# A change to a kernel

A Trainium2 kernel in raw Bass. Each change is traced through the code before it is run; then its result is given, and at the end why.

## The inputs

From the reference program:

~~~python
D_MODEL = 1024
BATCH = 1
SEQ = 512
DEPTH = 2
A_GROUPS = 8
A_GROUP_DIM = 64
A_WIDTH = A_GROUPS * A_GROUP_DIM
A_CHUNK = 128
B_HEADS = 8
B_HEAD_DIM = 64
B_WIDTH = B_HEADS * B_HEAD_DIM
B_BRANCHES = ((128, 1), (512, 4), (2048, 16))
B_BLOCK = 128
C_HEADS = 4
C_DK = 128
C_DV = 256
C_GATE_RANK = 16
C_TAU = 16.0
C_CHUNK = 64
D_FF = 2816
CONV_W = 3
EPS = 1e-6
NEG = -1e30
N_EVEN = (DEPTH + 1) // 2
N_ODD = DEPTH // 2
EVEN_IN = 2 * A_WIDTH + 3 * B_WIDTH
ODD_IN = 2 * C_HEADS * C_DK + 2 * C_HEADS * C_DV + C_GATE_RANK
N_HEADS_ATTN = 8
HEAD_DIM = 64
N_KV_GROUPS = 2
HEADS_PER_GROUP = N_HEADS_ATTN // N_KV_GROUPS
D_ATTN = N_HEADS_ATTN * HEAD_DIM
D_KV = N_KV_GROUPS * HEAD_DIM
D_CONV = D_MODEL - D_ATTN
CONV_WIDTH = 3
CMP_BLOCK = 32
CMP_STRIDE = 16
CMP_OVERLAP = CMP_BLOCK // CMP_STRIDE
CMP_HIDDEN = 256
SEL_BLOCK = 64
SEL_RATIO = SEL_BLOCK // CMP_STRIDE
N_SELECT = 16
WINDOW = 512
Q_BLOCK = 128
ROPE_THETA = 500000.0
ROPE_DIM = HEAD_DIM // 4
NEG_INF = -1e30
def setup_inputs(seed=0):
    out = dict(first_inputs(seed))
    for name, value in second_inputs(seed + 1).items():
        if name != "x":
            out[name + "_2"] = value
    return out
def setup_inputs(seed=0):
    import zlib
    import numpy as np
    out = dict(_drawn_inputs(seed))
    spreads = {}
    factors = {'ev_a_ln_b': 8.0,
     'ev_q_g': 5.195,
     'ev_k_g': 4.489,
     'ffn_conv_b': 4.357,
     'cmp_pe_k_2': 8.0,
     'cmp_pe_v_2': 2.941,
     'ffn2_norm_post_2': 2.714}
    for name, (base, spread) in spreads.items():
        noise = np.random.default_rng([zlib.crc32(name.encode()), seed]).standard_normal(out[name].shape)
        drawn = base * np.exp(spread * noise) if base else spread * noise
        out[name] = __import__('jax').numpy.asarray(drawn.astype(out[name].dtype))
    for name, factor in factors.items():
        out[name] = (out[name] * factor).astype(out[name].dtype)
    return out
~~~

## The kernel

This version passes the check below. Parts that the changes do not touch are left out, as marked.

~~~python
from contextlib import ExitStack
import numpy as np
import concourse.bass as bass
from concourse import mybir
F32 = mybir.dt.float32
F32R = mybir.dt.float32r
I32 = mybir.dt.int32
ALU = mybir.AluOpType
ACT = mybir.ActivationFunctionType
AX = mybir.AxisListType
P = 128
T = 512
D = 1024
KT = D // P
FF = 2816
FT = FF // P
# ... lines 17 to 22 left out
RING = 4
AHEAD = 2
PARTS = 4
# ... lines 26 to 31 stand in the diff
    at = 0
    for name, n in (("norm", N_NORMS * 8), ("post", N_POST * 8), ("lng", 4), ("lnb", 4), ("qkg", 2),
                    ("fcw", 2 * FT * 3), ("fcb", 2 * FT), ("ba", 4), ("hg", 2), ("cw", 2 * 12),
# ... lines 35 to 47 left out
class Count:
# ... lines 49 to 53 left out
    def __call__(self, sem, k=1):
# ... lines 55 to 57 left out
    def skip(self, sem, k=1):
        self.n[id(sem)] = self.n.get(id(sem), 0) + k
    def loop(self, eng, trips, body):
        before, marks = dict(self.n), (self.chunk, self.group)
# ... lines 62 to 71 left out
class Nowhere:
# ... lines 73 to 75 left out
    tensor_copy = reciprocal = memset = matmul = transpose = dma_start = copy_predicated = _self
# ... lines 77 to 83 left out
class Core:
    def __init__(self, nc, ctx):
        self.nc = nc
        def at(name, shape, offset, dt=F32, parts=P):
            t = nc.alloc_sbuf_tensor_at(name, [parts, *shape], dt, offset=offset)
            n = -(-int(np.prod(shape)) * 4 // 32) * 32
            return t, offset + n
# ... lines 91 to 93 left out
        self.h_hi, o = at("h_hi", [KT, T], HH, F32R)
        HL = o
        self.h_lo, o = at("h_lo", [KT, T], HL, F32R)
# ... lines 97 to 100 left out
        RAW = o
        self.stage, o = at("stage", [RING, CHUNK], RAW)
# ... lines 103 to 111 stand in the diff
        self.gate, o = at("gate", [2, T + 2], o)
        self.par, o = at("par", [PCOLS], o)
# ... lines 114 to 119 stand in the diff
        self.one = self.ones[:, 0:1]
        assert o <= nc.sbuf_usable_end, (o, nc.sbuf_usable_end)
        self.y, _ = at("y", [KT, T], HH)
        M1, M2 = MH + 8 * T * 4, ML + 8 * T * 4
        self.ev_qk, _ = at("ev_qk", [8, T], M1)
        self.ev_u, _ = at("ev_u", [4, T], M1 + 16384)
        self.ev_mask, _ = at("ev_mask", [T], M1 + 24576)
        self.tri, _ = at("tri", [P], M1 + 26624)
        self.ev_vx, _ = at("ev_vx", [TT, 512], M2)
        self.ev_bs, _ = at("ev_bs", [4, P], M2 + 8192)
        self.ev_vtok, _ = at("ev_vtok", [TT, 512], M2 + 16384)
        self.ev_ws, _ = at("ev_ws", [8, P], M2 + 24576)
        self.ev_mix, _ = at("ev_mix", [4, T], ML + 8192)
        self.ev_p = [at(f"ev_p{i}", [2, T], o)[0] for i, o in enumerate((M2, M2 + 4096, M2 + 10240))]
        self.ev_pT, _ = at("ev_pT", [2, 2, T], HL)
        self.od_q, _ = at("od_q", [4, T], M1)
        self.od_k, _ = at("od_k", [4, T], M1 + 8192)
        self.od_b, _ = at("od_b", [T], M1 + 16384)
        self.od_e1, _ = at("od_e1", [T], M1 + 18432)
        self.od_e2, _ = at("od_e2", [T], M1 + 20480)
        self.od_e3, _ = at("od_e3", [T], M1 + 22528)
        self.od_s0, _ = at("od_s0", [4, CW], M1 + 24576)
        self.od_vtok, _ = at("od_vtok", [TT, 1024], M2)
        self.od_at, _ = at("od_at", [TT, P], M2 + 18432)
        self.od_ga, _ = at("od_ga", [T], M2 + 20480)
        self.od_reset, _ = at("od_reset", [T], M2 + 22528)
        self.od_wa, _ = at("od_wa", [512], M2 + 24576)
        self.od_mask, _ = at("od_mask", [P], M2 + 26624, I32)
        self.od_decays, _ = at("od_decays", [4, 8], M2 + 27648)
        self.od_kstoks, _ = at("od_kstoks", [4, T], ML + 8192)
        self.od_s1, _ = at("od_s1", [3, CW], MH + 12288)
        self.od_t1, _ = at("od_t1", [T], ML)
        self.od_t2, _ = at("od_t2", [T], ML + 2048)
        self.od_r, _ = at("od_r", [8, T], MH)
        self.b_q, _ = at("b_q", [4, T], M1)
        self.b_qr, _ = at("b_qr", [4, T], M1 + 8192)
        self.b_flat, _ = at("b_flat", [1024], M1 + 12288)
        self.b_u = [at("b_u0", [2, T], M1 + 20480)[0], at("b_u1", [2, T], ML + 8192)[0]]
        self.b_vbd, _ = at("b_vbd", [2, 4, HD], M1 + 16384)
        self.b_pcT, _ = at("b_pcT", [2, T], M1 + 18432)
        self.b_amask, _ = at("b_amask", [T], MH + 4160)
        self.b_den, _ = at("b_den", [4, 4], M1 + 24064)
        self.b_nmax, _ = at("b_nmax", [4, 4], M1 + 24128)
        self.b_cst, _ = at("b_cst", [2, 16], M1 + 24192)
        self.b_k, _ = at("b_k", [2, T], M1 + 24576)
        self.b_cmask0, _ = at("b_cmask0", [TT, 4, 32], M1 + 24576)
        self.b_r, _ = at("b_r", [2, 2, T], M2)
        self.b_a_hi, _ = at("b_a_hi", [2, 16 * 64], M2 + 8192, F32R)
        self.b_a_lo, _ = at("b_a_lo", [2, 16 * 64], M2 + 16384, F32R)
        self.b_p, _ = at("b_p", [3, 2, T], M2)
        self.b_pT, _ = at("b_pT", [2, 2, T], M2 + 12288)
        self.b_oT, _ = at("b_oT", [4, T], M2 + 20480)
        self.b_w2k, _ = at("b_w2k", [2, P], M2 + 24576)
        self.b_w2v, _ = at("b_w2v", [2, HD], M2 + 25600)
        self.b_hT, _ = at("b_hT", [2, 2, 4, 32], M2 + 26112)
        self.b_kc, _ = at("b_kc", [32], M2 + 28160)
        self.b_va, _ = at("b_va", [2, TT, 2, HD], MH)
        self.b_cos, _ = at("b_cos", [T], MH + 4160)
        self.b_g, _ = at("b_g", [TT, 24], MH + 6208)
        self.b_identr, _ = at("b_identr", [P], MH + 7104, F32R)
        self.b_valid, _ = at("b_valid", [1], MH + 7616)
        self.b_sin, _ = at("b_sin", [T], MH + 8192)
        self.b_ang, _ = at("b_ang", [T], MH + 10240)
        self.b_pos, _ = at("b_pos", [T], MH + 12288, I32)
        self.b_turn, _ = at("b_turn", [P], MH + 14336)
        self.b_y, _ = at("b_y", [4, T], ML)
        self.b_kv, _ = at("b_kv", [2, T], ML + 8192)
        self.b_h = [at("b_h0", [CW], ML + 12288)[0], at("b_h1", [CW], ML + 15360)[0]]
        self.b_cmask, _ = at("b_cmask", [TT, 4, 32], ML + 13312, F32R)
# ... lines 189 to 193 left out
        def sem(name):
            return ctx.enter_context(nc.semaphore(name))
# ... lines 196 to 201 left out
        self.ones_loaded = sem("ones_loaded")
# ... lines 203 to 209 left out
        self.chunk_done = sem("chunk_done")
        self.group_taken = sem("group_taken")
        self.h_hi_done = sem("h_hi_done")
        self.h_lo_done = sem("h_lo_done")
        self.x_ready = sem("x_ready")
# ... lines 215 to 220 stand in the diff
        self.score_masked = sem("score_masked")
        self.exp_ready = sem("exp_ready")
# ... lines 223 to 317 left out
        self.spread_ready = sem("spread_ready")
        self.rstd_copied = sem("rstd_copied")
# ... lines 320 to 340 left out
def chunk_products(pe, n, c, acc, hi, lo, nk, k0=0, start=True, stop=True, wait_k=None, mt=2, at={}):
    s = n.chunk % RING
    if n.chunk > 0:
        pe.wait_ge(c.w_lo_done, n(c.w_lo_done))
    for k in range(nk):
        if n.chunk == 0 and k % 2 == 0:
            pe.wait_ge(c.part_lo, k // 2 + 1)
        if k in at:
            at[k]()
        if wait_k is not None:
            pe.wait_ge(wait_k, n(wait_k))
        for m in range(mt):
            w = (c.w_hi[:, s, k, m * P:(m + 1) * P], c.w_lo[:, s, k, m * P:(m + 1) * P])
            r = (hi[:, k0 + k, :], lo[:, k0 + k, :])
            for j, (a, b) in enumerate(((1, 0), (0, 1), (0, 0))):
                last = pe.matmul(acc[:, m, :], w[a], r[b], start=start and k == 0 and j == 0,
                                 stop=stop and k == nk - 1 and j == 2)
    last.then_inc(c.chunk_done, 1)
    n.chunk += 1
def token_products(pe, n, c, acc, at={}):
    s = n.chunk % RING
    pe.wait_ge(c.w_lo_done, n(c.w_lo_done))
    for k in range(KT):
        if k in at:
            at[k]()
        for t in range(TT):
            out = acc[:, t // 2, t % 2 * CW:(t % 2 + 1) * CW]
            r = slice(t * P, (t + 1) * P)
            for j, (x, w) in enumerate(((c.h_hi, c.w_lo), (c.h_lo, c.w_hi), (c.h_hi, c.w_hi))):
# ... lines 370 to 382 left out
def extra_slot(n, c):
    n.group += 1
    n.flip += 1
    n.skip(c.group_taken)
    return c.mp[1]
def slot_after_extra(pe, n, c):
    pe.wait_ge(c.group_taken, n(c.group_taken, 0))
    n.skip(c.group_taken)
    n.group += 1
    return c.ps[n.slot(-1)]
def token_sums(pe, bank, ones, src, start, stop):
    for i in range(TT):
        last = pe.matmul(bank[:, i:i + 1], src[:, i * P:(i + 1) * P], ones[:, 0:1],
                         start=start and i == 0, stop=stop and i == TT - 1)
    return last
def sum_squares(pe, n, c):
# ... lines 399 to 404 stand in the diff
    return last
def spread(pe, n, c):
    pe.wait_ge(c.rstd_ready, n(c.rstd_ready))
    spread_columns(pe, c, c.m[1], c.col[:, 0:4]).then_inc(c.spread_ready, 1)
def norm_hooks(pe, n, c):
    return {1: lambda: sum_squares(pe, n, c), 3: lambda: spread(pe, n, c)}
def first_pair(pe, n, c, accs):
    slots = [n.chunk % RING, (n.chunk + 1) % RING]
# ... lines 413 to 419 stand in the diff
                w = (c.w_hi[:, slots[j], k, m * P:(m + 1) * P], c.w_lo[:, slots[j], k, m * P:(m + 1) * P])
                pe.matmul(accs[j][:, m, :], w[1], c.h_hi[:, k, :], start=k == 0, stop=False)
                pe.matmul(accs[j][:, m, :], w[0], c.h_hi[:, k, :], start=False, stop=False)
        pe.wait_ge(c.h_lo_done, n(c.h_lo_done))
        for j in range(2):
            for m in range(2):
                last = pe.matmul(accs[j][:, m, :], c.w_hi[:, slots[j], k, m * P:(m + 1) * P], c.h_lo[:, k, :],
# ... lines 427 to 430 left out
def first_chunk(pe, n, c, acc):
    s = n.chunk % RING
    pe.wait_ge(c.w_lo_done, n(c.w_lo_done))
    for k in range(KT):
        pe.wait_ge(c.h_hi_done, n(c.h_hi_done))
        for m in range(2):
            w = (c.w_hi[:, s, k, m * P:(m + 1) * P], c.w_lo[:, s, k, m * P:(m + 1) * P])
            pe.matmul(acc[:, m, :], w[1], c.h_hi[:, k, :], start=k == 0, stop=False)
            pe.matmul(acc[:, m, :], w[0], c.h_hi[:, k, :], start=False, stop=False)
        pe.wait_ge(c.h_lo_done, n(c.h_lo_done))
        for m in range(2):
            last = pe.matmul(acc[:, m, :], c.w_hi[:, s, k, m * P:(m + 1) * P], c.h_lo[:, k, :],
# ... lines 443 to 459 left out
def keep_busy(pe, c, k):
    for _ in range(k):
        pe.matmul(c.m[3][:, 0:P], c.ident[:, :], c.ones[:, :], start=True, stop=True)
def first_sums(pe, n, c):
    pe.wait_ge(c.p_total, n(c.p_total))
    token_sums(pe, c.m[0], c.ones, c.acc[:, 0, :], True, False)
def last_sums(pe, n, c):
    pe.wait_ge(c.p_sqb, n(c.p_sqb, 4))
    token_sums(pe, c.m[0], c.ones, c.sq[:, 1, :], False, True).then_inc(c.ssq_ready, 1)
    keep_busy(pe, c, 3)
    spread(pe, n, c)
# ... lines 471 to 477 stand in the diff
            chunk_products(e, n, c, group_slot(e, n, c), c.h_hi, c.h_lo, KT)
    n.loop(pe, 4, lambda e, i: (pair(e, 2 * i), pair(e, 2 * i + 1)))
    pair(pe, FPAIRS - 1)
def ffn_down_tensor(pe, n, c, post):
    c.result_slot[post] = n.slot()
    for g in range(4):
        acc = group_slot(pe, n, c)
        for j, nk in enumerate(DOWN_K):
# ... lines 486 to 489 left out
            else:
                chunk_products(pe, n, c, acc, c.hid_hi, c.hid_lo, nk, 8 * j, j == 0, j == 2)
    if post is not None:
        last_sums(pe, n, c)
def out_tensor(pe, n, c):
    def two_groups(e, i):
        for _ in range(2):
            chunk_products(e, n, c, group_slot(e, n, c), c.hid_hi, c.hid_lo, KT)
    chunk_products(pe, n, c, group_slot(pe, n, c), c.hid_hi, c.hid_lo, KT, wait_k=c.hid_lo_done)
    chunk_products(pe, n, c, group_slot(pe, n, c), c.hid_hi, c.hid_lo, KT)
    chunk_products(pe, n, c, group_slot(pe, n, c), c.hid_hi, c.hid_lo, KT)
    chunk_products(pe, n, c, group_slot(pe, n, c), c.hid_hi, c.hid_lo, KT)
def split_next(act, n, c):
    s = n.chunk % RING
    act.wait_ge(c.w_loaded[s], n(c.w_loaded[s], 16))
    act.activation(c.w_hi[:, s, :, :].rearrange("p k n -> p (k n)"), c.stage[:, s, :], ACT.Copy)\
        .then_inc(c.w_hi_done, 1)
    n.chunk += 1
def norm_std(act, n, c):
    act.wait_ge(c.ssq_ready, n(c.ssq_ready))
    act.activation(c.col[:, 0:4], c.m[0][:, 0:4], ACT.Sqrt, bias=c.eps, scale=1.0 / D).then_inc(c.std_ready, 1)
def norm_copy(act, n, c):
    n.skip(c.acc_ready, 2)
# ... lines 513 to 518 stand in the diff
    for j in range(2):
        col = PC["norm"] + norm * 8
        act.activation(tile(c.h_hi, 2 * m + j), tile(c.x, 2 * m + j), ACT.Copy,
                       scale=c.par[:, bass.ds(col + 2 * m + j, 1)]).then_inc(c.h_hi_done, 1)
    act.wait_ge(c.acc_ready, n(c.acc_ready))
    carry(act, c, True)
    act.activation(c.sq[:, :, :], two(c.x, m), ACT.Square).then_inc(c.sq_ready, 1)
def ffn_in_scalar(act, n, c, conv):
    def pair(e, i, last=False):
        e.wait_ge(c.gate_ready, n(c.gate_ready))
        if conv is not None:
            for j in range(2):
                f = 2 * i + j
                col = PC["fcw"] + conv * FT * 3
                e.activation(c.sq[:, j, :], c.gate[:, j, 0:T], ACT.Identity,
                             bias=c.par[:, bass.ds(PC["fcb"] + conv * FT + f, 1)],
                             scale=c.par[:, bass.ds(col + f, 1)]).then_inc(c.conv_tap, 1)
# ... lines 536 to 541 left out
        n.skip(c.group_taken, 2)
        e.wait_ge(c.val_ready, n(c.val_ready))
        e.activation(two(c.hid_hi, i), c.val[:, :, :], ACT.Copy).then_inc(c.hid_hi_done, 1)
        if not last:
# ... lines 546 to 552 stand in the diff
    if post is None:
        for m in range(4):
            for _ in range(chunks):
# ... lines 556 to 558 left out
    for m in range(4):
        for _ in range(chunks):
            split_next(act, n, c)
        acc = c.ps[(c.result_slot[post] + m) % 2]
# ... lines 563 to 570 left out
        else:
# ... lines 572 to 574 left out
            act.activation(c.col[:, 4:5], c.eps, ACT.Sqrt)
            act.wait_ge(c.chunk_done, n.chunk - AHEAD)
            act.activation(c.sq[:, 1, :], acc[:, 1, :], ACT.Square).then_inc(c.p_sqb, 1)
    n.skip(c.group_taken, 4)
    norm_std(act, n, c)
    n.skip(c.spread_ready)
    if norm is None:
        return
    for k in range(KT):
        act.wait_ge(c.x_ready, n(c.x_ready))
        col = PC["norm"] + norm * 8 + k
        act.activation(c.h_hi[:, k, :], c.x[:, k, :], ACT.Copy, scale=c.par[:, col:col + 1])\
# ... lines 587 to 591 left out
        if k == 7:
            act.wait_ge(c.acc_ready, n(c.acc_ready, 2))
            act.activation(c.sq[:, :, :], two(c.x, 3), ACT.Square).then_inc(c.sq_ready, 1)
    n.skip(c.acc_ready, 2)
# ... lines 596 to 601 stand in the diff
    dve.wait_ge(c.rstd_copied, n(c.rstd_copied))
def add_squares(dve, n, c):
    dve.wait_ge(c.sq_ready, n(c.sq_ready))
    dve.wait_ge(c.acc_ready, n(c.acc_ready))
    dve.tensor_tensor(c.acc[:, :, :], c.acc[:, :, :], c.sq[:, :, :], ALU.add)\
        .then_inc(c.acc_ready, 1)
# ... lines 608 to 613 stand in the diff
    if j >= 2:
        dve.wait_ge(c.acc_ready, n(c.acc_ready, 2))
    dve.tensor_tensor(c.acc[:, :, :], c.acc[:, :, :], (c.sq, c.val, c.sq)[j - 1][:, :, :], ALU.add)\
        .then_inc(c.acc_ready, (2, 2, 1)[j - 1])
def clear_squares(dve, n, c):
    dve.memset(c.acc[:, :, :], 0.0).then_inc(c.acc_ready, 1)
def next_h_vector(dve, n, c, m, norm):
    col = PC["norm"] + norm * 8
    for j in range(2):
        dve.wait_ge(c.h_hi_done, n(c.h_hi_done))
        dve.scalar_tensor_tensor(
            tile(c.h_lo, 2 * m + j), tile(c.x, 2 * m + j), c.par[:, bass.ds(col + 2 * m + j, 1)],
            tile(c.h_hi, 2 * m + j).bitcast(F32), ALU.mult, ALU.subtract).then_inc(c.h_lo_done, 1)
    add_squares(dve, n, c)
def ffn_in_vector(dve, n, c, conv):
    rstd = over_tiles(c.rstd[:, :])
    def pair(e, i, extra=False):
        e.wait_ge(c.chunk_done, n(c.chunk_done))
        e.tensor_tensor(c.gate[:, :, 2:], c.ps[n.slot()][:, :, :], rstd, ALU.mult)\
# ... lines 633 to 635 left out
        if conv is not None:
            e.memset(c.gate[:, :, 0:2], 0.0).then_inc(c.gate_ready, 1)
            for j in range(2):
                e.wait_ge(c.conv_tap, n(c.conv_tap))
                for k in (1, 2):
# ... lines 641 to 643 left out
                    e.scalar_tensor_tensor(c.sq[:, j, :], c.gate[:, j, k:k + T],
                                           c.par[:, bass.ds(col + 2 * i + j, 1)], c.sq[:, j, :],
                                           ALU.mult, ALU.add).then_inc(c.conv_sum, 1)
                n.skip(c.conv_sum)
# ... lines 648 to 650 left out
        e.tensor_tensor(c.val[:, :, :], (c.mp[1] if extra else c.ps[n.slot()])[:, :, :], rstd, ALU.mult)\
# ... lines 652 to 657 left out
            .then_inc(c.val_ready, 1)
        e.wait_ge(c.val_ready, n(c.val_ready))
# ... lines 660 to 666 stand in the diff
    if post is None:
        clear_squares(dve, n, c)
        for m in range(4):
            n.skip(c.chunk_done, chunks - 1)
            dve.wait_ge(c.chunk_done, n(c.chunk_done))
            acc = c.ps[n.slot()]
            n.group += 1
# ... lines 674 to 680 stand in the diff
        return dve.tensor_scalar(c.y[:, 2 * m + b, :], acc[:, b, :], c.par[:, col:col + 1], None, ALU.mult)
    for m in range(4):
        acc = c.ps[n.slot()]
        n.group += 1
        n.skip(c.chunk_done, chunks - 1)
        if m < 3:
# ... lines 687 to 690 left out
            n.skip(c.p_sqa)
            if m >= 1:
                if m == 2:
                    dve.wait_ge(c.p_add, n(c.p_add))
                dve.tensor_tensor(c.acc[:, :, :], c.acc[:, :, :], c.sq[:, :, :], ALU.add).then_inc(c.p_add, 1)
        else:
            dve.wait_ge(c.p_add, n(c.p_add))
            dve.tensor_tensor(c.acc[:, 0, :], c.acc[:, 0, :], c.acc[:, 1, :], ALU.add).then_inc(c.nsa_step, 1)
            dve.wait_ge(c.nsa_step, n(c.nsa_step))
            dve.wait_ge(c.p_sqa, n(c.p_sqa))
            dve.tensor_tensor(c.acc[:, 0, :], c.acc[:, 0, :], c.sq[:, 0, :], ALU.add).then_inc(c.p_total, 1)
            gained(acc, m, 0)
            n.skip(c.chunk_done)
            dve.wait_ge(c.p_sqb, n(c.p_sqb))
            gained(acc, m, 1).then_inc(c.group_taken, 1)
    n.skip(c.group_taken, 4)
    dve.wait_ge(c.group_taken, n(c.group_taken, 0))
    rstd_column(dve, n, c)
    dve.wait_ge(c.spread_ready, n(c.spread_ready))
    if norm is None:
        for m in range(5):
# ... lines 712 to 714 left out
            if m >= 1:
                dve.wait_ge(c.post_y, n(c.post_y))
                dve.tensor_tensor(two(c.x, m - 1), two(c.x, m - 1), two(c.y, m - 1), ALU.add)\
                    .then_inc(c.last_ready, 1)
        return
    def low(k):
        col = PC["norm"] + norm * 8 + k
        dve.wait_ge(c.h_hi_done, n(c.h_hi_done))
        dve.scalar_tensor_tensor(c.h_lo[:, k, :], c.x[:, k, :], c.par[:, col:col + 1],
                                 c.h_hi[:, k, :].bitcast(F32), ALU.mult, ALU.subtract).then_inc(c.h_lo_done, 1)
    for k in range(KT):
        dve.tensor_tensor(c.y[:, k, :], c.y[:, k, :], c.m[1][:, :], ALU.mult).then_inc(c.post_y, 1)
        dve.wait_ge(c.post_y, n(c.post_y))
        dve.tensor_tensor(c.x[:, k, :], c.x[:, k, :], c.y[:, k, :], ALU.add).then_inc(c.x_ready, 1)
        n.skip(c.x_ready)
# ... lines 730 to 732 left out
            low(k - 1)
        if k in (5, 7):
# ... lines 735 to 741 stand in the diff
def ev_ends(s):
    return s % TT == TT - 1
# ... lines 744 to 747 left out
def even_tensor(pe, n, c, norm):
    pe.wait_ge(c.ones_loaded, 16)
    pe.wait_ge(c.blockones_loaded, 16)
    pe.wait_ge(c.ident_loaded, 16)
    def z(**kw):
        chunk_products(pe, n, c, group_slot(pe, n, c), c.h_hi, c.h_lo, KT, **kw)
    def zv(at={}):
# ... lines 755 to 760 left out
    def row_sums():
        pe.wait_ge(c.ws_ready, 1)
        for m in range(4):
            for hh in range(2):
                last = pe.matmul(c.m[3][HD * hh:HD * hh + HD, m * P:(m + 1) * P], c.ones[:, 0:HD],
# ... lines 766 to 822 left out
    z(at={4: lambda: sum_squares(pe, n, c), 6: lambda: spread(pe, n, c)})
    z(at={3: head_norm})
    z(at={3: head_norm, 5: row_sums})
    zv(at={3: head_norm})
    zv(at={3: head_norm})
# ... lines 828 to 840 left out
def even_scalar(act, n, c, norm, a, out):
# ... lines 842 to 876 left out
    def high(m):
        act.wait_ge(c.mixed, n(c.mixed))
        act.activation(c.hid_hi[:, m, :], c.ev_u[:, m, :], ACT.Copy).then_inc(c.hid_hi_done, 1)
# ... lines 880 to 917 left out
    for s in range(2, EV_N + 5):
        if s >= 4 and s - 4 < EV_N and ev_ends(s - 4):
            m = EV_STEPS[s - 4][0]
            act.wait_ge(c.pair_ready, m + 1)
            act.activation(c.hid_hi[:, 4 + m, :], c.m[2 + m % 2][:, :], ACT.Copy).then_inc(c.hid_hi_done, 1)
# ... lines 923 to 931 left out
def even_vector(dve, n, c, norm):
    rstd = over_tiles(c.rstd[:, :])
    def take(dst):
        dve.wait_ge(c.chunk_done, n(c.chunk_done))
        dve.tensor_tensor(dst, c.ps[n.slot()][:, :, :], rstd, ALU.mult).then_inc(c.group_taken, 1)
# ... lines 937 to 943 left out
    def finish(j):
        dve.wait_ge(c.head_std, n(c.head_std, 2))
        dve.reciprocal(c.val[:, :, :], c.val[:, :, :]).then_inc(c.head_recip, 1)
# ... lines 947 to 963 left out
    def means():
        dve.wait_ge(c.gelu_ready, 2)
        mean = c.stat[:, 40:44]
        dve.tensor_tensor(mean, c.stat[:, 32:36], c.stat[:, 36:40], ALU.add).then_inc(c.od_chain, 1)
        dve.wait_ge(c.od_chain, n(c.od_chain))
        dve.tensor_scalar(mean, mean, -1.0 / 512, None, ALU.mult).then_inc(c.xn_ready, 1)
    def centred():
        dve.wait_ge(c.ln_std, 1)
        dve.reciprocal(c.stat[:, 44:48], c.stat[:, 44:48]).then_inc(c.od_chain, 1)
# ... lines 973 to 977 left out
    def mixed(m):
# ... lines 979 to 982 left out
        dve.scalar_tensor_tensor(c.ev_mix[:, m, :].rearrange("p (t s) -> p t s", t=TT),
                                 c.m[m][:, :].rearrange("p (t s) -> p t s", t=TT), c.par[:, col:col + 1],
                                 over_tiles(c.ev_bs[:, m, :], TT), ALU.mult, ALU.add).then_inc(c.mix_taken, 1)
# ... lines 986 to 1003 left out
    def shares(s):
# ... lines 1005 to 1007 left out
        dve.reciprocal(c.stat[:, u:u + 2], c.stat[:, u:u + 2]).then_inc(c.share_ready, 1)
# ... lines 1009 to 1124 left out
    def zv(at={}):
# ... lines 1126 to 1128 left out
    z(at={**norm_hooks(pe, n, c), 7: lambda: logits(0)})
    z()
    z(at={4: lambda: turn(0), 5: lambda: logits(1)})
# ... lines 1132 to 1134 left out
    z(at={2: lambda: sums(0), 5: lambda: spread_head(0)})
    zv({0: lambda: turn(3), 2: lambda: attn(1), 5: lambda: late_kv(1), 7: lambda: output(1)})
    z(at={2: lambda: sums(1), 5: lambda: spread_head(1)})
    zv({2: lambda: attn(2), 5: lambda: late_kv(2), 7: lambda: output(2)})
    z(at={2: lambda: sums(2), 4: lambda: spread_head(2), 5: lambda: attn(3), 7: lambda: late_kv(3)})
    z(at={1: lambda: output(3), 4: lambda: sums(3), 6: lambda: spread_head(3)})
    out_tensor(pe, n, c)
def odd_scalar(act, n, c, norm, a, out):
# ... lines 1143 to 1145 left out
    def decay(h):
        bias = c.par[:, PC["ba"] + h:PC["ba"] + h + 1]
        act.wait_ge(c.logit_ready, n(c.logit_ready))
        act.activation(c.od_t1[:, :], c.m[3][:, :], ACT.Abs, bias=bias).then_inc(c.abs_ready, 1)
        act.wait_ge(c.abs_ready, n(c.abs_ready))
        act.activation(c.od_t1[:, :], c.od_t1[:, :], ACT.Exp, scale=-1.0).then_inc(c.abs_ready, 1)
        act.wait_ge(c.abs_ready, n(c.abs_ready))
        act.activation(c.od_t1[:, :], c.od_t1[:, :], ACT.Ln, bias=c.one).then_inc(c.ln_ready, 1)
    def exps(h):
        act.wait_ge(c.decay_ready, n(c.decay_ready))
        act.activation(c.od_e1[:, :], c.od_b[:, :], ACT.Exp, scale=1.0 / TAU).then_inc(c.od_exp, 1)
        act.wait_ge(c.left_ready, n(c.left_ready))
        act.activation(c.od_e3[:, :], c.od_e3[:, :], ACT.Exp, scale=1.0 / TAU).then_inc(c.od_exp, 1)
        act.activation(c.od_e2[:, :], c.od_b[:, :], ACT.Exp, scale=-1.0 / TAU).then_inc(c.od_exp, 1)
    def keys(h):
        act.wait_ge(c.ks_turned, n(c.ks_turned))
        act.activation(c.od_kstoks[:, h, :], c.m[3][:, :], ACT.Copy).then_inc(c.kstok_ready, 1)
# ... lines 1163 to 1173 left out
    def high(h):
        act.wait_ge(c.mixed, n(c.mixed))
        act.activation(c.hid_hi[:, 2 * h:2 * h + 2, :], head_out(c, h)[:, :, :], ACT.Copy).then_inc(c.hid_hi_done, 1)
# ... lines 1177 to 1222 left out
def odd_vector(dve, n, c, norm):
# ... lines 1224 to 1236 left out
    def decay(h):
        dve.wait_ge(c.ln_ready, n(c.ln_ready))
        dve.tensor_scalar(c.od_t2[:, :], c.m[3][:, :], c.par[:, PC["ba"] + h:PC["ba"] + h + 1], 0.0,
                          ALU.add, ALU.min).then_inc(c.od_chain, 1)
        dve.wait_ge(c.od_chain, n(c.od_chain))
        dve.tensor_tensor(c.od_t2[:, :], c.od_t2[:, :], c.od_t1[:, :], ALU.subtract).then_inc(c.od_chain, 1)
# ... lines 1243 to 1267 left out
    def states(h, js):
        dve.wait_ge(c.kv_ready, n(c.kv_ready))
        for j in js:
            if j == 0:
                dve.tensor_copy(state(c, 1), kv_cell(c, 0)).then_inc(c.state_ready, 1)
            else:
                dve.wait_ge(c.state_ready, n(c.state_ready))
                dve.scalar_tensor_tensor(state(c, j + 1), state(c, j), c.od_decays[:, h, j:j + 1],
                                         kv_cell(c, j), ALU.mult, ALU.add).then_inc(c.state_ready, 1)
# ... lines 1277 to 1288 left out
    def head_rstd(h):
        dve.wait_ge(c.half_std, n(c.half_std))
        dve.reciprocal(c.stat[:, 40:44], c.stat[:, 40:44]).then_inc(c.half_rstd, 1)
# ... lines 1292 to 1305 left out
    def low(h):
        o = head_out(c, h)
        dve.wait_ge(c.hid_hi_done, n(c.hid_hi_done))
        for k in range(2):
            dve.tensor_tensor(c.hid_lo[:, 2 * h + k, :], o[:, k, :], c.hid_hi[:, 2 * h + k, :].bitcast(F32),
                              ALU.subtract).then_inc(c.hid_lo_done, 1)
# ... lines 1312 to 1385 left out
    i, _, brs = STEPS[s]
    w = (i + 1) * P
    return c.b_p[:, s % 3, hh, r * w:(r + 1) * w]
def nsa_tensor(pe, n, c, l, norm, post):
# ... lines 1390 to 1392 left out
        acc = group_slot(pe, n, c)
# ... lines 1394 to 1512 left out
    def half_sums():
        pe.wait_ge(c.a_sum, 5 * l + 1)
        token_sums(pe, c.m[2], c.ones, c.acc[:, 0, :], True, True).then_inc(c.half_ssq, 1)
    def half_spread():
# ... lines 1517 to 1523 stand in the diff
    turn_v()
    compressed(0)
# ... lines 1526 to 1554 left out
    z(at={4: lambda: scores(0), 6: lambda: scores(1)})
# ... lines 1556 to 1568 left out
    def half(acc, s, k0, start, stop, at={}):
# ... lines 1570 to 1579 left out
    def o_sums():
        pe.wait_ge(c.a_sum, 5 * l + 5)
        token_sums(pe, c.m[0], c.ones, c.acc[:, 1, :], True, True).then_inc(c.half_ssq, 1)
# ... lines 1583 to 1598 left out
    chunk_products(pe, n, c, group_slot(pe, n, c), c.hid_hi, c.hid_lo, KT)
    chunk_halves(pe, n, c, group_slot(pe, n, c), c.hid_hi, c.hid_lo, KT, 0, True, lambda: first_sums(pe, n, c))
# ... lines 1601 to 1613 stand in the diff
    act.dma_start(c.b_w2k[:, :, :], a["w2k"][l]).then_inc(c.w2_loaded, 16)
    act.dma_start(c.b_w2v[:, :, :], a["w2v"][l]).then_inc(c.w2_loaded, 16)
# ... lines 1616 to 1621 left out
    n.skip(c.b_masks_loaded, 16)
    act.activation(c.b_identr[:, :], c.ident[:, :], ACT.Copy).then_inc(c.masks_turned, 1)
    act.activation(c.b_cmask[:, :, :, :], c.b_cmask0[:, :, :, :], ACT.Copy)\
        .then_inc(c.masks_turned, 1)
    def token_values(b):
        act.wait_ge(c.tok_ready, n(c.tok_ready))
        act.activation(c.b_va[:, b, :, :, :], c.m[3][:, :].rearrange("p (t g d) -> p t g d", t=TT, g=2),
                       ACT.Copy).then_inc(c.tok_copied, 1)
    def rounded(kv):
        act.wait_ge(c.a_ready, n(c.a_ready, 2))
        act.activation(c.b_a_hi[:, kv, 0:16 * BOTH], c.b_flat[:, 0:16 * BOTH], ACT.Copy)\
# ... lines 1633 to 1636 left out
    def turned_h():
        act.wait_ge(c.cmp_turned, n(c.cmp_turned))
        for k in range(2):
            last = act.activation(
                c.b_hT[:, k, :, :, 0:N_CMP],
                c.m[3][:, k * BOTH:(k + 1) * BOTH].rearrange("p (g n) -> p g n", g=2).unsqueeze(2)
                .to_broadcast([P, 2, 4, N_CMP]), ACT.Copy)
# ... lines 1644 to 1687 left out
    for hh in range(2):
        act.wait_ge(c.a_probT, 50 * l + hh + 1)
        act.activation(c.b_pcT[:, hh, :], c.m[hh][:, :], ACT.Copy).then_inc(c.a_copied, 1)
# ... lines 1691 to 1693 left out
    for s in range(N_STEPS + 4):
# ... lines 1695 to 1703 left out
        if 2 <= s < N_STEPS + 2:
            i, m, brs = STEPS[s - 2]
            w = (i + 1) * P * len(brs)
            for hh in range(2):
                act.wait_ge(c.a_probT, 50 * l + 2 * s - 2 + hh + 1)
                act.activation(c.b_pT[:, (s - 2) % 2, hh, 0:w], c.m[hh][:, 0:w], ACT.Copy).then_inc(c.a_copied, 1)
        if s < N_STEPS:
            i, m, brs = STEPS[s]
            w = (i + 1) * P
            for hh in range(2):
                for r, br in enumerate(brs):
                    u = 2 * hh + br
                    act.wait_ge(c.a_max, 64 * l + exps_until(s) + hh * len(brs) + r + 1)
                    act.activation(step_prob(c, s, hh, r), step_prob(c, s, hh, r), ACT.Exp, scale=-1.0,
                                   bias=c.b_nmax[:, s % 4, u:u + 1],
# ... lines 1719 to 1737 left out
    act.activation(c.col[:, 0:4], c.m[0][:, 0:4], ACT.Sqrt, bias=c.eps, scale=1.0 / 512).then_inc(c.half_std, 1)
    for m in range(4):
        act.wait_ge(c.a_val, 4 * l + m + 1)
        act.activation(c.hid_hi[:, m, :], c.b_oT[:, m, :], ACT.Copy).then_inc(c.hid_hi_done, 1)
    n.skip(c.group_taken, 14)
    result_scalar(act, n, c, 1, norm, post)
def nsa_vector(dve, n, c, l, norm, post):
    def take(dst, scale=1.0, extra=False):
# ... lines 1746 to 1773 left out
    def rope_q(j):
# ... lines 1775 to 1783 left out
        step(dve.tensor_tensor(q, q, c.gate[:, :, 0:T], ALU.add))
    def flat(kv):
        for g in range(2):
            o = c.b_flat[:, 0:16 * BOTH].rearrange("p (j g n) -> p j g n", j=16, g=2)[:, :, g, :]
            src = c.b_r[:, kv, g, :].rearrange("p (n j t) -> p j n t", n=32, j=8)
            for half in range(2):
                x = src[:, :, half:half + N_CMP, 0]
                e = c.par[:, PC["pe"] + 32 * l + 16 * kv + 8 * half:][:, 0:8]
                last = dve.tensor_tensor(o[:, 8 * half:8 * half + 8, :], x,
                                         e.unsqueeze(2).to_broadcast([P, 8, N_CMP]), ALU.add)
# ... lines 1794 to 1797 left out
        dve.tensor_tensor(c.b_a_lo[:, kv, w], c.b_flat[:, w], c.b_a_hi[:, kv, w].bitcast(F32), ALU.subtract)\
# ... lines 1799 to 1801 left out
        else:
            n.skip(c.a_lo_done)
    def conv(j):
        u = c.b_u[j]
        step(dve.tensor_tensor(u[:, :, :], u[:, :, :], c.val[:, :, :], ALU.mult))
        for m in (2 * j, 2 * j + 1):
            w = [c.par[:, PC["cw"] + 12 * l + 4 * k + m:][:, 0:1] for k in range(3)]
            step(dve.tensor_scalar(c.b_y[:, m, :], u[:, m % 2, :], w[2], None, ALU.mult))
            for k, s in ((1, 1), (0, 2)):
                step(dve.scalar_tensor_tensor(c.b_y[:, m, s:], u[:, m % 2, 0:T - s], w[k],
                                              c.b_y[:, m, s:], ALU.mult, ALU.add))
    def hidden(kv):
        n.skip(c.chunk_done)
        dve.wait_ge(c.chunk_done, n(c.chunk_done))
        dve.tensor_copy(c.b_h[kv][0:BOTH, :], c.ps[n.slot()][0:BOTH, 0, 0:CW]).then_inc(c.group_taken, 1)
        n.group += 1
        dve.wait_ge(c.group_taken, n(c.group_taken))
        signal(c.cmp_taken)
# ... lines 1820 to 1826 stand in the diff
    dve.memset(c.b_vbd[:, :, :, :], 0.0)
    dve.memset(c.b_hT[:, :, :, :, N_CMP:32], 0.0)
# ... lines 1829 to 1851 left out
    dve.tensor_tensor(c.acc[0:24, 0, :], c.ps[n.slot()][0:24, 0, :], c.rstd[0:24, :], ALU.mult)\
# ... lines 1853 to 1899 left out
    def group_sums(s):
# ... lines 1901 to 1903 left out
        dve.tensor_reduce(c.acc[:, 1, i * P:(i + 1) * P], c.sq[:, 0, :].rearrange("p (m q) -> p q m", m=4), AX.X,
                          ALU.add).then_inc(c.a_sum, 1)
    for s in range(N_STEPS + 5):
# ... lines 1907 to 1925 left out
        if s == 4:
            dve.wait_ge(c.half_sq, n(c.half_sq, 2))
            step(dve.tensor_tensor(c.sq[:, :, :], c.sq[:, :, :], c.val[:, :, :], ALU.add))
            dve.tensor_tensor(c.acc[:, 0, :], c.sq[:, 0, :], c.sq[:, 1, :], ALU.add).then_inc(c.a_sum, 1)
        if s >= 5 and s - 5 < N_STEPS and group_ends(s - 5):
            group_sums(s - 5)
        if s == 7:
            dve.wait_ge(c.half_std, n(c.half_std))
            dve.reciprocal(c.col[:, 0:4], c.col[:, 0:4]).then_inc(c.half_rstd, 1)
# ... lines 1935 to 1949 left out
    dve.reciprocal(c.col[:, 0:4], c.col[:, 0:4]).then_inc(c.half_rstd, 1)
    dve.wait_ge(c.half_spread, n(c.half_spread))
    for m in range(TT + 1):
# ... lines 1953 to 1956 left out
        if m >= 1:
            dve.wait_ge(c.a_val, 4 * l + m)
            dve.wait_ge(c.hid_hi_done, n(c.hid_hi_done))
            dve.tensor_tensor(c.hid_lo[:, m - 1, :], c.b_oT[:, m - 1, :], c.hid_hi[:, m - 1, :].bitcast(F32),
                              ALU.subtract).then_inc(c.hid_lo_done, 1)
    result_vector(dve, n, c, 1, norm, post)
def build(nc, a, out, plan, n_chunks):
    ctx = ExitStack()
    with ctx:
# ... lines 1966 to 1992 left out
        def _(pool):
            n = Count()
            def low_part(e, chunk, s, first):
                if first and s == 0:
                    for p in range(PARTS):
                        e.wait_ge(c.part_hi, p + 1)
                        k = slice(2 * p, 2 * p + 2)
                        e.tensor_tensor(c.w_lo[:, 0, k, :].rearrange("p k n -> p (k n)"),
                                        c.stage[:, 0, p * PART:(p + 1) * PART],
                                        c.w_hi[:, 0, k, :].rearrange("p k n -> p (k n)").bitcast(F32),
                                        ALU.subtract).then_inc(c.part_lo, 1)
# ... lines 2004 to 2018 left out
        def _(act):
# ... lines 2020 to 2022 left out
            act.dma_start(c.ones[:, :], a["ones"]).then_inc(c.ones_loaded, 16)
# ... lines 2024 to 2027 left out
        def _(dve):
# ... lines 2029 to 2034 left out
            dve.memset(c.eps, EPS).then_inc(c.eps_ready, 1)
            for kind, kw in plan:
                VECTOR[kind](dve, n, c, **kw)
def first_scalar(act, n, c, norm, a, out):
    for p in range(PARTS):
        act.wait_ge(c.w_part[p], 16)
        act.activation(c.w_hi[:, 0, 2 * p:2 * p + 2, :].rearrange("p k n -> p (k n)"),
                       c.stage[:, 0, p * PART:(p + 1) * PART], ACT.Copy).then_inc(c.part_hi, 1)
        act.wait_ge(c.x_part[p], 16)
        for k in (2 * p, 2 * p + 1):
            col = PC["norm"] + norm * 8 + k
            act.activation(c.h_hi[:, k, :], c.x[:, k, :], ACT.Copy, scale=c.par[:, col:col + 1])\
# ... lines 2047 to 2049 left out
    split_next(act, n, c)
    for m, t in enumerate((c.acc, c.sq, c.val, c.sq)):
        if m == 3:
# ... lines 2053 to 2058 stand in the diff
        dve.wait_ge(c.h_hi_done, n(c.h_hi_done))
        dve.scalar_tensor_tensor(c.h_lo[:, k, :], c.x[:, k, :], c.par[:, col:col + 1],
                                 c.h_hi[:, k, :].bitcast(F32), ALU.mult, ALU.subtract).then_inc(c.h_lo_done, 1)
    for j in range(1, 4):
        gather_squares(dve, n, c, j)
    join_banks(dve, n, c)
def ffn_tensor(pe, n, c, conv, norm, post):
    if n.group == 0:
        pe.wait_ge(c.ones_loaded, 16)
# ... lines 2068 to 2091 left out
        after = 4 + 3 * (l + 1) if l == 0 else None
# ... lines 2093 to 2212 left out
~~~

## The check

Each version is built for the chip and then run in the instruction-level simulator with its race detector on. The run must end, and the outputs must be finite and agree with the reference within bounds. A version can fail by a data race, a semaphore race, a deadlock, NaN or inf, wrong values, a read of memory that it has not written, or a refusal by the build. The simulator fills memory that was never written with NaN and refuses most reads of bytes that still belong to an earlier tile.

## Change 1, to the kernel above

~~~diff
--- before.py
+++ after.py
@@ -26,6 +26,7 @@
 PART = CHUNK // PARTS
 TT = T // P
 N_NORMS = 10
+ODD_NORM = 2
 N_POST = 6
 PC = {}
 def _columns():
@@ -103,9 +104,12 @@
         self.w_lo, _ = at("w_lo", [RING, KT, CW], RAW, F32R)
         self.w_hi, o = at("w_hi", [RING, KT, CW], o, F32R)
         self.rstd, o = at("rstd", [T], o)
-        self.acc, o = at("acc", [2, T], o)
+        AC = o
+        self.acc, o = at("acc", [2, T], AC)
         SC = o
         self.sq, o = at("sq", [2, T], SC)
+        self.acc_hi, _ = at("acc_hi", [T], AC + T * 4, F32R)
+        self.acc_lo, _ = at("acc_lo", [T], SC, F32R)
         VA = o
         self.val, o = at("val", [2, T], VA)
         self.diag, _ = at("diag", [TT, P], o)
@@ -114,6 +118,7 @@
         self.ident, o = at("ident", [P], o)
         self.ones, o = at("ones", [P], o)
         self.blockones, o = at("blockones", [P], o)
+        self.ones_r, o = at("ones_r", [P], o, F32R)
         self.stat, o = at("stat", [64], o)
         self.col, o = at("col", [8], o)
         self.eps = self.stat[:, 60:61]
@@ -215,6 +220,9 @@
         self.sq_ready = sem("sq_ready")
         self.acc_ready = sem("acc_ready")
         self.ssq_ready = sem("ssq_ready")
+        self.ones_rounded = sem("ones_rounded")
+        self.acc_joined = sem("acc_joined")
+        self.rstd_inverted = sem("rstd_inverted")
         self.std_ready = sem("std_ready")
         self.rstd_ready = sem("rstd_ready")
         self.score_ready = sem("score_ready")
@@ -399,6 +407,12 @@
     n.skip(c.acc_ready, 5)
     pe.wait_ge(c.acc_ready, n(c.acc_ready))
     token_sums(pe, c.m[0], c.ones, c.acc[:, 0, :], True, True).then_inc(c.ssq_ready, 1)
+def spread_squares(pe, n, c):
+    n.skip(c.acc_ready, 5)
+    pe.wait_ge(c.ones_rounded, 1)
+    pe.wait_ge(c.acc_ready, n(c.acc_ready))
+    pe.matmul(c.m[1][:, :], c.ones_r[:, :], c.acc_hi[:, :], start=True, stop=False)
+    pe.matmul(c.m[1][:, :], c.ones_r[:, :], c.acc_lo[:, :], start=False, stop=True).then_inc(c.ssq_ready, 1)
 def spread_columns(pe, c, bank, cols):
     for i in range(TT):
         last = pe.transpose(bank[:, i * P:(i + 1) * P], cols[:, i:i + 1].to_broadcast([P, P]), c.ident[:, :])
@@ -413,7 +427,7 @@
     pe.wait_ge(c.w_lo_done, n(c.w_lo_done, 2))
     for k in range(KT):
         if k == KT - 1:
-            sum_squares(pe, n, c)
+            spread_squares(pe, n, c)
         pe.wait_ge(c.h_hi_done, n(c.h_hi_done))
         for j in range(2):
             for m in range(2):
@@ -471,7 +485,7 @@
     keep_busy(pe, c, 9)
 def ffn_in_tensor(pe, n, c):
     first_pair(pe, n, c, [group_slot(pe, n, c), extra_slot(n, c)])
-    chunk_products(pe, n, c, slot_after_extra(pe, n, c), c.h_hi, c.h_lo, KT, at={1: lambda: spread(pe, n, c)})
+    chunk_products(pe, n, c, slot_after_extra(pe, n, c), c.h_hi, c.h_lo, KT)
     chunk_products(pe, n, c, slot_after_extra(pe, n, c), c.h_hi, c.h_lo, KT)
     def pair(e, i):
         for _ in range(2):
@@ -513,6 +527,10 @@
     norm_std(act, n, c)
     act.wait_ge(c.spread_ready, n(c.spread_ready))
     act.activation(c.rstd[:, :], c.m[1][:, :], ACT.Copy).then_inc(c.rstd_copied, 1)
+def norm_root(act, n, c):
+    n.skip(c.acc_ready, 2)
+    act.wait_ge(c.ssq_ready, n(c.ssq_ready))
+    act.activation(c.rstd[:, :], c.m[1][:, :], ACT.Sqrt, bias=c.eps, scale=1.0 / D).then_inc(c.std_ready, 1)
 def next_h_scalar(act, n, c, m, ready, norm):
     if ready is not None:
         act.wait_ge(ready, n(ready))
@@ -546,7 +564,7 @@
             split_next(e, n, c)
     split_next(act, n, c)
     split_next(act, n, c)
-    norm_copy(act, n, c)
+    norm_root(act, n, c)
     n.loop(act, (FPAIRS - 1) // 2, lambda e, i: (pair(e, 2 * i), pair(e, 2 * i + 1)))
     pair(act, FPAIRS - 1, True)
 def result_scalar(act, n, c, chunks, norm, post):
@@ -596,6 +614,10 @@
 def rstd_column(dve, n, c):
     dve.wait_ge(c.std_ready, n(c.std_ready))
     dve.reciprocal(c.col[:, 0:4], c.col[:, 0:4]).then_inc(c.rstd_ready, 1)
+def norm_inverse(dve, n, c):
+    dve.wait_ge(c.std_ready, n(c.std_ready))
+    dve.reciprocal(c.rstd[:, :], c.rstd[:, :]).then_inc(c.rstd_inverted, 1)
+    dve.wait_ge(c.rstd_inverted, n(c.rstd_inverted))
 def norm_recip(dve, n, c):
     rstd_column(dve, n, c)
     n.skip(c.spread_ready)
@@ -608,6 +630,15 @@
 def join_banks(dve, n, c):
     dve.wait_ge(c.acc_ready, n(c.acc_ready))
     dve.tensor_tensor(c.acc[:, 0, :], c.acc[:, 0, :], c.acc[:, 1, :], ALU.add).then_inc(c.acc_ready, 1)
+    n.skip(c.acc_ready)
+def join_split(dve, n, c):
+    dve.wait_ge(c.acc_ready, n(c.acc_ready))
+    dve.tensor_tensor(c.acc[:, 0, :], c.acc[:, 0, :], c.acc[:, 1, :], ALU.add).then_inc(c.acc_joined, 1)
+    dve.wait_ge(c.acc_joined, n(c.acc_joined))
+    dve.tensor_copy(c.acc_hi[:, :], c.acc[:, 0, :]).then_inc(c.acc_joined, 1)
+    dve.wait_ge(c.acc_joined, n(c.acc_joined))
+    dve.tensor_tensor(c.acc_lo[:, :], c.acc[:, 0, :], c.acc_hi[:, :].bitcast(F32), ALU.subtract)\
+        .then_inc(c.acc_ready, 1)
     n.skip(c.acc_ready)
 def gather_squares(dve, n, c, j):
     dve.wait_ge(c.sq_ready, n(c.sq_ready, 2 if j == 1 else 1))
@@ -660,7 +691,7 @@
         e.wait_ge(c.hid_hi_done, n(c.hid_hi_done))
         e.tensor_tensor(two(c.hid_lo, i), c.val[:, :, :], two(c.hid_hi, i).bitcast(F32),
                         ALU.subtract).then_inc(c.hid_lo_done, 1)
-    norm_recip(dve, n, c)
+    norm_inverse(dve, n, c)
     pair(dve, 0, True)
     n.loop(dve, FPAIRS - 1, lambda e, i: pair(e, i + 1))
 def result_vector(dve, n, c, chunks, norm, post):
@@ -674,7 +705,7 @@
             dve.tensor_tensor(two(c.x, m), acc[:, :, :], two(c.x, m), ALU.add).then_inc(c.group_taken, 1)
             dve.wait_ge(c.group_taken, n(c.group_taken))
             next_h_vector(dve, n, c, m, norm)
-        join_banks(dve, n, c)
+        (join_banks if norm == ODD_NORM else join_split)(dve, n, c)
         return
     def gained(acc, m, b):
         col = PC["post"] + post * 8 + 2 * m + b
@@ -735,7 +766,7 @@
             gather_squares(dve, n, c, k // 2 - 1)
     low(7)
     gather_squares(dve, n, c, 3)
-    join_banks(dve, n, c)
+    join_split(dve, n, c)
 EVEN_SCALE = HD ** -0.5
 EV_STEPS = [(m, i) for m in range(4) for i in (range(TT) if m < 3 else range(TT - 1, -1, -1))]
 EV_N = len(EV_STEPS)
@@ -1517,7 +1548,7 @@
         pe.wait_ge(c.half_rstd, n(c.half_rstd))
         spread_columns(pe, c, c.m[2], c.col[:, 0:4]).then_inc(c.half_spread, 1)
     first_pair(pe, n, c, [group_slot(pe, n, c), extra_slot(n, c)])
-    chunk_products(pe, n, c, slot_after_extra(pe, n, c), c.h_hi, c.h_lo, KT, at={1: lambda: spread(pe, n, c)})
+    chunk_products(pe, n, c, slot_after_extra(pe, n, c), c.h_hi, c.h_lo, KT)
     chunk_products(pe, n, c, slot_after_extra(pe, n, c), c.h_hi, c.h_lo, KT)
     pe.wait_ge(c.turn_loaded, 16 * (l + 1))
     turn_k()
@@ -1601,13 +1632,10 @@
     last_sums(pe, n, c)
 def nsa_scalar(act, n, c, l, norm, post, a, out):
     split_next(act, n, c)
-    n.skip(c.acc_ready, 2)
-    norm_std(act, n, c)
+    norm_root(act, n, c)
     act.wait_ge(c.nsa_free, n(c.nsa_free))
     act.dma_start(c.b_pos[:, :], a["pos"]).then_inc(c.pos_loaded, 16)
     act.dma_start(c.b_turn[:, :], a["b_turn"]).then_inc(c.turn_loaded, 16)
-    act.wait_ge(c.spread_ready, n(c.spread_ready))
-    act.activation(c.rstd[:, :], c.m[1][:, :], ACT.Copy).then_inc(c.rstd_copied, 1)
     split_next(act, n, c)
     act.dma_start(c.b_cmask0[:, :, :, :], a["b_cmask"]).then_inc(c.b_masks_loaded, 16)
     act.dma_start(c.b_valid[:, :], a["b_valid"]).then_inc(c.b_masks_loaded, 16)
@@ -1820,7 +1848,7 @@
     def gated(j):
         y = c.b_y[:, 2 * j:2 * j + 2, :]
         step(dve.tensor_tensor(y, y, c.val[:, :, :], ALU.mult))
-    norm_recip(dve, n, c)
+    norm_inverse(dve, n, c)
     take(c.sq[:, :, :])
     signal(c.kc_taken)
     take(c.b_u[0][:, :, :], extra=True)
@@ -2053,6 +2081,8 @@
             act.wait_ge(c.acc_ready, n(c.acc_ready, 2))
         act.activation(t[:, :, :], two(c.x, m), ACT.Square).then_inc(c.sq_ready, 1)
     n.skip(c.acc_ready, 2)
+    act.wait_ge(c.ones_loaded, 16)
+    act.activation(c.ones_r[:, :], c.ones[:, :], ACT.Copy).then_inc(c.ones_rounded, 1)
 def first_vector(dve, n, c, norm):
     for k in range(KT):
         col = PC["norm"] + norm * 8 + k
~~~

### Trace

1. Hunks in order.
 - `ODD_NORM = 2`: a constant.
 - Layout: `acc_hi` at `AC + T*4` (bytes of `acc[:,1,:]`), `acc_lo` at `SC` (bytes of `sq[:,0,:]`), and a new `ones_r`, 512 bytes.
 - Semaphores `ones_rounded`, `acc_joined`, `rstd_inverted`.
 - `spread_squares`: two matmuls into `c.m[1]`, incrementing `ssq_ready`.
 - `first_pair` calls it at k=7 in place of `sum_squares`.
 - `ffn_in_tensor` and `nsa_tensor` drop the `spread` hook.
 - `norm_root`: ACT takes Sqrt of `m[1]` into `rstd`, incrementing `std_ready`; used in ffn and nsa.
 - `norm_inverse`: DVE reciprocal of `rstd` in place.
 - `join_split`: joins the banks, then writes `acc_hi` and `acc_lo`.
 - `result_vector` selects the join, by norm in one path and always split in the other.
 - `nsa_scalar` loses the `spread_ready` wait and the copy.
 - `first_scalar` writes `ones_r`.

2. Does each consumer get the matching join? `sum_squares` reads `acc[:,0,:]` only, which both joins produce. `spread_squares` needs `acc_hi` and `acc_lo`. The users of `first_pair` are ffn and nsa. `first_vector` ends in `join_banks`, and the first mixer, even, uses `sum_squares`. The following ffn comes from `result_vector` with post None and norm 1, so it is split. Odd (norm 2) gets `join_banks` and uses `norm_hooks`. Norms 3 and 4 are split. The printed `after = 4 + 3 * (l + 1)` gives 7 for layer 0, which agrees with odd at 2. The post path feeds nsa or ffn unless `norm` is None, where it returns before the join, so split is right there.

3. Counts of `acc_ready`. Gather path: increments 2+2+1, then one from the join, total 6. Add path: memset 1, four adds, join 1, also 6. `join_split` increments `acc_ready` only on its last instruction. PE does `n.skip(c.acc_ready, 5)` and then waits on one more: 6. ACT skips 2 in `norm_root` as `norm_copy` did. All agree.

4. Inside `join_split`: `acc_hi` overwrites `acc[:,1,:]`, which the first add reads. The copy waits on `acc_joined` 1, so that read has finished. `acc_lo` overwrites `sq[:,0,:]`, last read by the final `gather_squares` or `add_squares`; `join_split` opens with a wait on the `acc_ready` that this add incremented. The subtract waits on the second `acc_joined` before reading `acc_hi`. Its inputs are SBUF at partition 0, so the quadrants match. Closed.

5. Can anyone overwrite `sq` or `acc` before PE has read `acc_lo`? ffn: ACT writes `sq` after `gate_ready`, which DVE increments after `norm_inverse`, which waits on `std_ready`, after `ssq_ready`, which the second matmul increments. The Trainium skill (TensorE page) says matmuls start and complete in program order, so both operands are consumed by then. nsa: `take(c.sq...)` follows `norm_inverse` on DVE. Any ACT Square into `sq` for the norm came before the join. No overlap.

6. `m[1]` is now written earlier than the old spread. Which reads could still be open? In the post path DVE multiplies `c.y[:, k, :]` by `c.m[1]` and waits on `post_y` for each k, before `join_split`; `acc_ready` therefore follows the last read. After even and odd, reads of `m[1]` feed `hid_hi`/`hid_lo`, which the out products need, and `acc_ready` follows those products. After an ffn with post None the last printed reader is that ffn's own `norm_root`, finished before DVE's pairs. So no PSUM collision is printed. The extra group sits in `mp[1]`, which already coexisted with spread into `m[1]`: the old spread ran before the extra group was taken, so the banks are disjoint.

7. Next PE write of `m[1]` after `norm_root`: the fourth chunk's `slot_after_extra` waits for `group_taken`, which needs `take` or the first pair, after `norm_inverse`. Any later write to `m[1]` is behind the ACT read.

8. `rstd` as a target: ACT writes it once `ssq_ready` arrives, which follows `acc_ready` from DVE. Earlier DVE readers of `rstd` lie before that on a strict FIFO engine, in the previous phase, whose groups had been taken and waited on. DVE then inverts after `std_ready` and waits on `rstd_inverted` before the first multiply. Closed.

9. Dropped handshakes. `rstd_ready`: DVE no longer increments it in ffn/nsa and PE no longer waits. `spread_ready`: PE, ACT and the `norm_recip` skip all drop one each. `rstd_copied`: ACT and DVE both drop one. `std_ready` and `ssq_ready` keep one per norm. The counts stay aligned, and no cycle is formed: `acc_ready` needs `h_hi_done`, squares and, of PE, only work that comes before `spread_squares`.

10. What else did the removed ACT wait on `spread_ready` order? It implied `first_pair` was complete. `split_next` now writes `w_hi` without it, but waits on `w_loaded[s]`, whose DMA fills `stage`, the same bytes as `w_lo`; that DMA must follow the slot's earlier matmuls. Its wait lines are left out. The `b_cmask0` DMA still follows `nsa_free` and `ssq_ready`, hence all of the previous phase.

11. Operands. `ones_r` is written by an ACT Copy to F32R, the same way as `b_identr`, after `ones_loaded`; PE waits on `ones_rounded` 1. `acc_hi` and `acc_lo` are F32R writes by DVE. Output is [128,512] fp32, one bank, start then accumulate. A ones matrix as stationary gives the partition sum on every row, so `rstd` is already broadcast. Splitting into hi and lo keeps fp32-like accuracy. Sqrt with `scale=1.0 / D` and `eps`, then reciprocal, equals the earlier column.

12. Space: growth is 512 bytes. Visible parts come to about 200 KiB for h, x, hid and weights, plus about 22 KiB of rest, so the region is nearly full, assuming x is 16 KiB and hid is two of 44 KiB. `PCOLS` and `nc.sbuf_usable_end` are not printed, so the total cannot be closed in bytes. This is the one open item.

13. Forecast: no fault was reached. The riskiest new access is the `acc_lo` write over `sq[:,0,:]`, closed by `dve.wait_ge(c.acc_ready, n(c.acc_ready))` at the top of `join_split`. The remaining doubt is the unclosed space sum. A pass is expected.

Verdict before the run: it passes the check (chance of passing: 82 in 100).

### Result

The version passed the check. It also gave the right result on a Trainium2 chip.

## Why change 1 passed

A near version failed with a data race:

~~~text
RaceCondition: Single-core race (core 0)
READ(rstd_57) without proper synchronization with prior op WRITE(rstd_57) which is DVE instruction #201, but this READ is only synchronized with DVE instructions through #200.
Prior Instruction I-15108 : DVE Reciprocal wait:S[std_ready]>=2 out=[dt.float32@rstd_57_set:[[512, 128], [1, 512]]] in=[dt.float32@rstd_57_set:[[512, 128], [1, 512]]]  update:S[rstd_ready]++1
Current Instruction I-15111 : DVE TensorTensor wait:S[chunk_done]>=15 out=[dt.float32@gate_64_set+2:[[1028, 128], [514, 2], [1, 512]]] in=[dt.float32@main0_set:[[1024, 128], [1, 1024]], dt.float32@rstd_57_set:[[512, 128], [0, 2], [1, 512]]] op=AluOpType.mult  update:S[group_taken]++1
~~~

From that version to this one:

~~~diff
--- before.py
+++ after.py
@@ -223,4 +223,5 @@
         self.ones_rounded = sem("ones_rounded")
         self.acc_joined = sem("acc_joined")
+        self.rstd_inverted = sem("rstd_inverted")
         self.std_ready = sem("std_ready")
         self.rstd_ready = sem("rstd_ready")
@@ -413,5 +414,4 @@
     pe.matmul(c.m[1][:, :], c.ones_r[:, :], c.acc_hi[:, :], start=True, stop=False)
     pe.matmul(c.m[1][:, :], c.ones_r[:, :], c.acc_lo[:, :], start=False, stop=True).then_inc(c.ssq_ready, 1)
-    n.skip(c.rstd_ready)
 def spread_columns(pe, c, bank, cols):
     for i in range(TT):
@@ -617,6 +617,6 @@
 def norm_inverse(dve, n, c):
     dve.wait_ge(c.std_ready, n(c.std_ready))
-    dve.reciprocal(c.rstd[:, :], c.rstd[:, :]).then_inc(c.rstd_ready, 1)
-    dve.wait_ge(c.rstd_ready, n(c.rstd_ready))
+    dve.reciprocal(c.rstd[:, :], c.rstd[:, :]).then_inc(c.rstd_inverted, 1)
+    dve.wait_ge(c.rstd_inverted, n(c.rstd_inverted))
 def norm_recip(dve, n, c):
     rstd_column(dve, n, c)
~~~

The weak place is `norm_inverse`: the reciprocal writes `rstd` in place and a later instruction on the same engine reads it. The Trainium skill (VectorE page) states that the DRAIN does not make a same-engine read-after-write safe, so a semaphore is needed.

`dve.wait_ge(c.rstd_inverted, n(c.rstd_inverted))` supplies it. Only `norm_inverse` increments and counts `rstd_inverted`, so each wait needs that call's own reciprocal.

The near version waited on `rstd_ready`, which `rstd_column` also increments: `dve.reciprocal(c.col[:, 0:4], c.col[:, 0:4]).then_inc(c.rstd_ready, 1)`. No printed DVE line counts that increment in `n`. By the code, the even norm raises the semaphore to 1, and the first `norm_inverse` then waits for 1, already met.

The message agrees. The reciprocal waits on `S[std_ready]>=2`, so it belongs to the second norm, and the `TensorTensor` writing `gate_64_set+2` is synchronized with DVE only through #200, while the reciprocal is #201. Its own wait, `chunk_done>=15`, concerns PE.

The near version's `n.skip(c.rstd_ready)` corrected only PE's count. With the separate semaphore, PE's count needs no skip.

The trace in hindsight. Step 8 decided it, with "waits on `rstd_inverted` before the first multiply", but it did not check that no other instruction increments that semaphore, which is what the near version got wrong.

Step 9 is false in "DVE no longer increments it in ffn/nsa and PE no longer waits": for a post norm, `result_vector` still calls `rstd_column` and `last_sums` still calls `spread`. Only the input norm of ffn and nsa drops the pair.

The pass settles the space sum left open in step 12 and, for the simulated program, the left-out lines behind step 10. Step 2's norm numbers for the first ffn, step 8's earlier `rstd` readers and step 10's DMA order rested on left-out lines or inference.

To carry over. When a same-engine wait protects a buffer rewritten in place, check that every increment of its semaphore is counted by the waiting engine; an uncounted earlier increment lets the wait pass before the write.
